# A change to a kernel

A Trainium2 kernel in raw Bass. Each change is traced through the code before it is run; then its result is given, and at the end why.

## The inputs

From the reference program:

~~~python
D_MODEL = 1024
BATCH = 1
SEQ = 512
DEPTH = 2
HEAD_DIM = 64
MEM_LEN = 256
NORM_EPS = 1e-6
Q_BLOCK = 128
NEG_INF = -1e30
FORCE_SCORE = 1e9
NSA_HEADS = 8
NSA_KV_HEADS = 2
NSA_GROUP = NSA_HEADS // NSA_KV_HEADS
NSA_CMP_LEN = 32
NSA_CMP_STRIDE = 16
NSA_SEL_LEN = 64
NSA_TOP_N = 8
NSA_WINDOW = 512
NSA_Q_BLOCK = 64
SWA_HEADS = 8
SWA_KV_HEADS = 2
SWA_GROUP = SWA_HEADS // SWA_KV_HEADS
SWA_WINDOW = 128
MLA_HEADS = 8
MLA_Q_RANK = 256
MLA_KV_RANK = 128
MLA_NOPE_DIM = 64
MLA_ROPE_DIM = 32
MLA_V_DIM = 64
ROPE_THETA = 10000.0
FOX_HEADS = 8
XA_HEADS = 4
N_BRANCH = 4
BRANCH_WIDTH = 512
D_FF = ((8 * D_MODEL + 3 * 256 - 1) // (3 * 256)) * 256
NSA_Q_COLS = NSA_HEADS * HEAD_DIM
NSA_KV_COLS = NSA_KV_HEADS * HEAD_DIM
SWA_Q_COLS = SWA_HEADS * HEAD_DIM
SWA_KV_COLS = SWA_KV_HEADS * HEAD_DIM
FOX_COLS = FOX_HEADS * HEAD_DIM
IN_COLS = sum(IN_SPLITS)
kernel_name = "hybrid_nsa_swa_mla_fox_gated_trunk"
~~~

The reference program's inputs, by name, type and shape:

~~~text
x: float32 [1, 512, 1024]
mem: float32 [1, 256, 1024]
positions: int32 [1, 512]
mix_norm_pre: float32 [2, 1024]
w_in: float32 [2, 1024, 4032]
nsa_cmp_w: float32 [2, 2, 32, 64, 64]
nsa_cmp_pe: float32 [2, 2, 32, 64]
swa_sinks: float32 [2, 8]
mla_q_norm: float32 [2, 256]
mla_w_q_up: float32 [2, 256, 768]
mla_kv_norm: float32 [2, 128]
mla_w_kv_up: float32 [2, 128, 1024]
fox_f_bias: float32 [2, 8]
w_branch: float32 [2, 4, 512, 1024]
w_gate: float32 [2, 4, 1024, 1024]
w_out: float32 [2, 1024, 1024]
mix_norm_post: float32 [2, 1024]
xa_norm_pre: float32 [2, 1024]
xa_mem_norm: float32 [2, 1024]
xa_w_q: float32 [2, 1024, 256]
xa_w_kv: float32 [2, 1024, 512]
xa_w_o: float32 [2, 256, 1024]
xa_norm_post: float32 [2, 1024]
ffn_norm_pre: float32 [2, 1024]
ffn_w_in: float32 [2, 1024, 5632]
ffn_w_out: float32 [2, 2816, 1024]
ffn_norm_post: float32 [2, 1024]
~~~

## The kernel

This version passes the check below. Parts that the changes do not touch are left out, as marked.

~~~python
import math
from contextlib import ExitStack
import concourse.bass as bass
import numpy as np
from concourse import mybir
from concourse.alu_op_type import AluOpType as ALU
F32 = mybir.dt.float32
F32R = mybir.dt.float32r
I32 = mybir.dt.int32
ACT = mybir.ActivationFunctionType
P = 128
S = 512
NT = S // P
D = 1024
KT = D // P
L = 2
M = 256
MT = M // P
EPS = 1e-6
HD = 64
# ... lines 21 to 27 left out
NCP = NC + 1
WINDOW = 128
ROT = 32
# ... lines 31 to 33 left out
FF = ((8 * D + 3 * 256 - 1) // (3 * 256)) * 256
FK = FF // P
# ... lines 36 to 46 left out
    at, out = 0, {}
# ... lines 48 to 55 left out
CHUNKS = [("misc", 1), ("nsa", 10), ("gate0", 8), ("swa", 6), ("br0", 8), ("gate1", 8), ("mla", 3),
          ("br1", 8), ("qup", 8), ("kvup", 8), ("gate2", 8), ("br2", 8), ("fox", 12), ("gate3", 8), ("br3", 8),
          ("wout", 8), ("xkv", 4), ("xq", 2), ("xo", 8), ("ffin", 2 * FK), ("ffout", KT)]
CB, NCH = offsets(CHUNKS)
# ... lines 60 to 64 left out
ITEMS = [("nsa", 4), ("swa", 4), ("mla", 8), ("fox", 8), ("xa", XH)]
IB, NIT = offsets(ITEMS)
OUTS = [("nsa", 4), ("swa", 8), ("mla", 8), ("fox", 8), ("xa", XH)]
# ... lines 68 to 70 left out
NORMS = [("mix_pre", KT), ("mlaq", 2), ("mlakv", 1), ("mix_post", KT), ("xa_pre", KT), ("xa_post", KT),
         ("ffn_pre", KT), ("ffn_post", KT)]
SQB, NSQ = offsets(NORMS)
# ... lines 74 to 79 stand in the diff
SPLIT_INS = [("mix_norm", KT), ("mlaq", 2), ("mlakv", 1), ("mem", KT)]
SIB, NSI = offsets(SPLIT_INS)
assert NU % 2 == 0 and NCH % 2 == 0 and NTN % 2 == 0 and NHD % 2 == 0, (NU, NCH, NTN, NHD)
GAINS = [("mix_pre", KT), ("mix_post", KT), ("xa_pre", KT), ("mem", KT), ("xa_post", KT), ("ffn_pre", KT),
# ... lines 84 to 109 left out
        self.gate, self.filler, self.heads = gate, filler, heads
# ... lines 111 to 153 left out
def build(nc, x, mem, positions, mix_norm_pre, w_in, nsa_cmp_w, nsa_cmp_pe, swa_sinks, mla_q_norm, mla_w_q_up,
# ... lines 155 to 157 left out
    with ctx:
        def sb(name, shape, dt=F32, stack=ctx):
            return stack.enter_context(nc.sbuf_tensor(name, shape, dt))
        def sem(name):
            return ctx.enter_context(nc.semaphore(name))
# ... lines 163 to 167 left out
        h_lo = sb("h_lo", [P, KT, S], F32R)
        wide = sb("wide", [P, KT, S])
        ring = sb("ring", [P, RING, S])
# ... lines 171 to 177 stand in the diff
        mask = sb("mask", [P, S])
        cos_sin = sb("cos_sin", [P, S])
        narrow = sb("narrow", [P, S])
# ... lines 181 to 184 left out
        head_now = sb("head_now", [P, H, 2])
        evac_scale = sb("evac_scale", [P, 2, 12])
        pick = sb("pick", [P, H], F32R)
# ... lines 188 to 193 stand in the diff
        mean_sq = sb("mean_sq", [P, NT])
        mean_part = sb("mean_part", [P, NT])
        rstd = sb("rstd", [P, NT])
        rstd_hi = sb("rstd_hi", [P, NT], F32R)
        rstd_lo = sb("rstd_lo", [P, NT], F32R)
        half_neg = sb("half_neg", [P, NT])
# ... lines 200 to 211 left out
        acc = [ctx.enter_context(nc.psum_tensor(f"acc{k}", [P, S], F32)) for k in range(2)]
        scores = [ctx.enter_context(nc.psum_tensor(f"scores{k}", [P, S], F32)) for k in range(2)]
        turn = [ctx.enter_context(nc.psum_tensor(f"turn{k}", [P, S], F32)) for k in range(2)]
# ... lines 215 to 219 left out
        with ExitStack() as st:
# ... lines 221 to 229 left out
            with ExitStack() as setup:
# ... lines 231 to 238 left out
                mem_ms = sb("mem_ms", [P, 3, MT], F32, setup)
# ... lines 240 to 265 left out
        rstd_rows = squares[:, 0, :]
        SUMS, RBC = scores[0], scores[1]
# ... lines 268 to 274 left out
        acc_free = [sem(f"acc_free{k}") for k in range(2)]
# ... lines 276 to 289 left out
        divided = sem("divided")
        out_high = sem("out_high")
        nsa_out = sem("nsa_out")
# ... lines 293 to 298 stand in the diff
        part_sums = sem("part_sums")
        mean_parted = sem("mean_parted")
        rstd_high = sem("rstd_high")
# ... lines 302 to 313 left out
        pairs_pe = sem("pairs_pe")
# ... lines 315 to 366 left out
        s_mem_rstd = sem("s_mem_rstd")
        s_mem_square = sem("s_mem_square")
        s_mem_mean = sem("s_mem_mean")
# ... lines 370 to 393 left out
            return l * NU + 2 * j + u
        def free_at(l, c, q, j):
# ... lines 396 to 403 stand in the diff
            c += CB[name]
            wait_apart(eng, acc_free[c % 2], free_at(l, c, 1, 0) + 1)
# ... lines 406 to 411 left out
        def units(eng, name, body, first=0, count=None):
# ... lines 413 to 422 left out
        SHAPE = {"misc": (1, KT, P), "nsa": (1, KT, P), "swa": (1, KT, P), "mla": (1, KT, P), "fox": (1, KT, P),
# ... lines 424 to 432 left out
        def _(sp):
# ... lines 434 to 447 left out
            def load(l, name, k, j, src, kts, cols):
                u = UB[name] + k
                sp.wait_ge(w_ready, unit_at(l, u, j) + 1)
                sp.dma_start(slot(u, kts, cols), src).then_inc(w_raw[u % 2], 16)
            sp.wait_ge(s_slot, 1)
            for l in range(L):
# ... lines 454 to 468 left out
                def gate(b):
# ... lines 470 to 482 left out
                for k in range(2):
# ... lines 484 to 486 left out
                    cols = q_up_v[l, :, :, k * 4 * (HD + ROT):(k + 1) * 4 * (HD + ROT)].rearrange(
                        "p k (h c) -> p k h c", h=4)
                    with nc.allow_non_contiguous_dma(reason="rotary halves, exchanged"):
                        for kt in range(QR // P):
                            for to, c in ((HD + ROT, HD + ROT // 2), (HD + 3 * ROT // 2, HD)):
                                sp.dma_start(heads[:, kt, :, to:to + ROT // 2],
                                             cols[:, kt, :, c:c + ROT // 2]).then_inc(turned_raw[k], 16)
                        sp.dma_start(heads[:, 0, :, 0:HD + ROT], cols[:, 0, :, :]).then_inc(turned_raw[k], 16)
                        sp.dma_start(heads[:, 1, :, 0:HD + ROT], cols[:, 1, :, :]).then_inc(w_raw[u % 2], 16)
# ... lines 496 to 519 left out
        def _(pool):
            pool.sem_inc(summed, CREDIT)
# ... lines 522 to 567 left out
            pool.wait_ge(s_masked, 2 * NT)
            for i in range(NT):
                k0, w = SWA.keys(i)
# ... lines 571 to 578 stand in the diff
                    sq = l * NSQ + (SQB[name] + c)
                    pool.wait_ge(squared, sq + 1)
                    if c == 0:
                        nc.gpsimd.tensor_tensor(square_sum[:, :], squares[:, 0, :], zero[:, 0:1].to_broadcast([P, S]),
                                                ALU.add).then_inc(summed, 1)
                    else:
# ... lines 585 to 595 stand in the diff
                for cv in range(2):
                    pool.dma_start(pair_w[cv], nsa_cmp_w[l, cv].rearrange("(m p) d e -> (p d) m e", p=2)).then_inc(
                        pairs_raw, 16)
# ... lines 599 to 607 left out
                pool.wait_ge(w_used, unit_at(l, UB["nsa"] + len(NSA_AT) - 1, 0) + 3)
# ... lines 609 to 625 left out
        def _(act):
# ... lines 627 to 630 left out
            def next_unit(l, name, k, j):
                split_high_part(l, UB[name] + k + 1, j)
            def evac(l, name, k, j, n, out_ap, in_ap=None, func=ACT.Copy, scale=1.0):
# ... lines 634 to 636 left out
                src = acc[c % 2][0:out_ap.shape[0], 0:out_ap.shape[-1]]
                nc.scalar.activation(out_ap, src, func, scale=scale).then_inc(acc_free[c % 2], 1)
            def project(l, name, to, scale=1.0, table=None):
                q = SHAPE[name][0]
                def body(k, j):
                    next_unit(l, name, k, j)
                    for n in range(q):
                        by = scale if table is None else evac_scale[:, table, bass.ds(2 * j + k, 1)]
                        evac(l, name, k, j, n, to(k * q + n, 2 * q * j), scale=by)
# ... lines 646 to 652 stand in the diff
            def split_chunk(l, name, c, dst, src):
                act.wait_ge(split_in, l * NSI + (SIB[name] + c + 1))
                nc.scalar.activation(dst, src, ACT.Copy).then_inc(split_high, 1)
            def gained_chunk(l, name, c):
                dst = gained_hi[c] if name == "mix_pre" else h_hi[:, c, :]
                nc.scalar.activation(dst, trunk[:, c, :], ACT.Copy,
                                     scale=gains[:, bass.ds(l * NG + (GB[name] + c), 1)]).then_inc(split_high, 1)
                square_chunk(l, name, c, trunk[:, c, :])
            def copy_rows(l, name):
                act.wait_ge(rbc_ready, l * NNORM + (NB_OF[name] + 2))
                nc.scalar.activation(rstd_rows, RBC[:, :], ACT.Copy).then_inc(rows_copied, 1)
            def turn_high_part(l, name, n, k, dst, src):
                t = l * NTN + n + (TB[name] + k)
                act.wait_ge(turned, t + 3)
                nc.scalar.activation(dst, src, ACT.Copy).then_inc(turn_high, 1)
# ... lines 668 to 682 left out
            def stage_nsa(l, n):
                wait_chunk_read(act, l, "nsa", 2 + n)
# ... lines 685 to 804 left out
            def gates_ahead(l):
                for k in range(GATES_AHEAD):
                    next_unit(l, "gate0", k, 0)
                    if k == 0:
                        act.wait_ge(w_used, unit_at(l, UB["nsa"] + len(NSA_AT) - 1, 0) + 3)
# ... lines 810 to 832 left out
            def out_chunk(l, name, k, j, n, scale, nm, c):
# ... lines 834 to 836 left out
                nc.scalar.activation(wide[:, c, :], acc[ch % 2][:, :], ACT.Copy, scale=scale).then_inc(acc_free[ch % 2], 1)
# ... lines 838 to 847 left out
            for c in range(KT):
                act.wait_ge(s_pe, c + 1)
                nc.scalar.activation(trunk[:, c, :], turn[c % 2][:, :], ACT.Copy).then_inc(s_act, 1)
            def memory_square(t):
                act.wait_ge(s_mem_in, 16)
                nc.scalar.activation(mem_t[:, t * MT * 2:(t + 1) * MT * 2, :].rearrange("p a b -> p (a b)"), mem_in[:, t, :],
                                     ACT.Square, accum_out=mem_ms[:, 0, t:t + 1]).then_inc(s_mem_square, 1)
            def memory_scaled(t):
                act.wait_ge(s_mem_rstd, 1)
                nc.scalar.activation(mem_in[:, t, :], mem_in[:, t, :], ACT.Copy,
                                     scale=mem_ms[:, 2, t:t + 1]).then_inc(s_mem_scaled, 1)
# ... lines 859 to 867 left out
            for l in range(L):
# ... lines 869 to 872 left out
                for c in range(KT):
                    act.wait_ge(trunk_new, l * NRS + (c + 1))
                    gained_chunk(l, "mix_pre", c)
                    if c == 1:
# ... lines 877 to 887 stand in the diff
                    if l == 0 and k == 0:
                        memory_scaled(0)
# ... lines 890 to 922 left out
                for k in range(2):
# ... lines 924 to 926 left out
                    for n in range(4):
                        c = 4 * k + n
                        act.wait_ge(rope, l * 12 + (6 + c))
                        nc.scalar.activation(proj[0:HD, c, :], acc[(CB["qup"] + c) % 2][0:HD, :], ACT.Copy,
                                             scale=-(HD + ROT) ** -0.5).then_inc(acc_free[(CB["qup"] + c) % 2], 1)
# ... lines 932 to 967 left out
                attend(l, XA, ("v_xa", 2, P, MT))
                for c in range(KT):
                    if c % 4 == 0:
                        next_unit(l, "xo", c // 4, 0)
                    out_chunk(l, "xo", c // 4, 0, c % 4, 1.0, "xa_post", c)
                next_unit(l, "ffin", 0, 0)
                act.wait_ge(w_used, unit_at(l, UB["ffin"], 0) + 2)
# ... lines 975 to 990 stand in the diff
                        if c < KT - 1 or n < 2:
                            next_unit(l, "ffout", 3 * c + n, 0)
                    ch = CB["ffout"] + c
                    act.wait_ge(w_used, unit_at(l, UB["ffout"] + 3 * c + 2, 0) + 3)
                    square_chunk(l, "ffn_post", c, acc[ch % 2][:, :])
                    nc.scalar.activation(wide[:, c, :], acc[ch % 2][:, :], ACT.Copy).then_inc(acc_free[ch % 2], 1)
            for n in range(2 * NT):
                act.wait_ge(s_pe, KT + n + 1)
                nc.scalar.activation(x_tok[:, n // 2, (n % 2) * S:(n % 2 + 1) * S], turn[n % 2][:, :],
                                     ACT.Copy).then_inc(s_act, 1)
        @block.tensor
        def _(pe):
            pe.sem_inc(w_used, CREDIT)
            pe.sem_inc(scored, 4 * NT)
            pe.sem_inc(turned, CREDIT)
            pe.sem_inc(applied, CREDIT)
            pe.sem_inc(rbc_ready, 1)
            def product(dst, lhs, rhs, n, count, last_sem=None, added=0):
                (lh, ll), (rh, rl) = lhs, rhs
                a, b = ((lh, rh), (lh, rl), (ll, rh))[n % 3]
                ins = nc.tensor.matmul(dst, a, b, start=(n == 0 and not added), stop=(n == count - 1))
                if last_sem is not None and n == count - 1:
                    ins.then_inc(last_sem, 1)
                return ins
            def weights(u, kts, cols, kt, c0, width):
                a = kt * cols + c0
                return w_hi[:, u % 2, a:a + width], w_lo[:, u % 2, a:a + width]
            def unit_terms(l, name, k, j, n0, n1, rhs, free=S):
                q, kts, width = SHAPE[name.rstrip("0123")]
                u = UB[name] + k
                per = 3 * kts
                for n in range(n0, n1):
                    m, r = divmod(n, per)
                    c = CB[name] + k * q + m
# ... lines 1025 to 1033 stand in the diff
                unit_terms(l, name, k, j, 0, 3 * q * kts, rhs, free)
            def h_rhs(kt):
                return h_hi[:, kt, :], h_lo[:, kt, :]
            def gained_rhs(kt):
                return gained_hi[kt], gained_lo[kt]
            def y_rhs(kt):
                return y_hi[:, kt, :], y_lo[:, kt, :]
# ... lines 1041 to 1045 left out
            def early_sums(l, name):
                pe.wait_ge(summed, l * NSQ + (SQB[name] + KT + 1))
                token_columns(PART_SUMS, square_sum, part_sums)
            def chunk_sums(l, name, c):
                n = dict(NORMS)[name]
                pe.wait_ge(squared, l * NSQ + (SQB[name] + c + 1))
                for i in range(NT):
# ... lines 1053 to 1058 stand in the diff
                token_columns(SUMS, squares[:, (n - 1) % 2, :], token_sums)
            def spread_rows(l, name):
                pe.wait_ge(rstd_split, l * NNORM + NB_OF[name] + 1)
                for i in range(NT):
                    for m, part in enumerate((rstd_hi, rstd_lo)):
                        ins = nc.tensor.matmul(RBC[:, i * P:(i + 1) * P], part[:, i:i + 1].to_broadcast([P, P]),
                                               ident_r[:, :], start=(m == 0), stop=(m == 1))
                ins.then_inc(rbc_ready, 1)
            def keep_busy(count):
                for _ in range(count):
                    nc.tensor.matmul(o_acc[0][:, :].rearrange("p (t f) -> p t f", t=NT), ident_r[:, :],
                                     ident_r[:, :].unsqueeze(1).to_broadcast([P, NT, P]), start=True, stop=True)
            def spread_rstd(l, name):
# ... lines 1072 to 1076 left out
                else:
                    for c in range(dict(NORMS)[name]):
                        chunk_sums(l, name, c)
                spread_rows(l, name)
                if name in ADDED:
                    keep_busy(10)
            def climb(l, name, first, second, rhs=h_rhs):
                def terms(unit, kt):
                    if kt == 0 or unit is first:
                        pe.wait_ge(split_ready, l * NSP + (SPB[name] + kt + 1))
# ... lines 1087 to 1102 stand in the diff
                    wait_apart(pe, turn_ready, l * NTN + n + (t + 1))
                else:
                    pe.wait_ge(turn_ready, l * NTN + n + (t + 1))
                return turn[t % 2]
            def value_turns(l, name, first, last, src, rows=P, tiles=NT):
                for n in range(first, last):
# ... lines 1109 to 1112 left out
            def attend(l, ps, values, then=None):
# ... lines 1114 to 1119 left out
                def score(s):
                    h, i = divmod(s, NT)
                    k0, w = ps.keys(i)
                    if ps in (SEL, WIN):
                        if s == 0:
                            pe.wait_ge(keys_ready, 2 * l + 1 + (ps is WIN))
# ... lines 1126 to 1179 left out
            def compressed_scores(l, b):
                for i in range(NT):
                    for g in range(GROUP):
                        h = GROUP * b + g
                        if i == 0 and g % 2 == 0:
                            pe.wait_ge(qk_ready, l * NIT + (IB["nsa"] + h // 2 + 1))
# ... lines 1186 to 1232 left out
            def when_split(l, name, rhs):
                waited = set()
                def of_chunk(kt):
                    if kt not in waited:
                        pe.wait_ge(split_ready, l * NSP + (SPB[name] + kt + 1))
                    waited.add(kt)
                    return rhs(kt)
                return of_chunk
            def project(l, name, rhs=h_rhs, free=S, first=0):
                units(pe, name, lambda k, j: whole_unit(l, name, k, j, rhs, free), first,
                      dict(UNITS)[name] - first)
# ... lines 1244 to 1265 left out
            def memory_turns(first):
                pe.wait_ge(s_mem_scaled, MT)
                for n in (first, first + 1):
                    if n >= 2:
                        pe.wait_ge(s_mem, n - 1)
                    for c in (2 * n, 2 * n + 1):
                        for t in range(MT):
                            ins = nc.tensor.transpose(o_acc[n % 2][:, c % 2 * M + t * P:c % 2 * M + (t + 1) * P],
                                                      mem_in[:, t, c * P:(c + 1) * P], ident[:, :])
                    ins.then_inc(s_mem_turned, 1)
# ... lines 1276 to 1282 stand in the diff
                        unit_terms(l, "nsa", k, 0, 12, 24, gained_rhs)
                    else:
                        whole_unit(l, "nsa", k, 0, gained_rhs)
                    if l == 0 and k in (1, 2):
                        memory_turns(2 * k - 2)
                    if k == 2:
                        wait_chunk_read(pe, l, "misc", 0)
# ... lines 1290 to 1375 left out
                keep_busy(6)
                wait_apart(pe, head_done, l * NHD + NHD + 2)
                xo_terms(0, 3, 6)
                xo_terms(1, 3, 6)
                for c in range(2, KT):
# ... lines 1381 to 1387 stand in the diff
                    pe.wait_ge(acc_free[ch % 2], free_at(l, ch, 1, 0))
                    for k, kts in enumerate(FF_UNITS):
                        u = UB["ffout"] + 3 * c + k
                        pe.wait_ge(w_ready, unit_at(l, u, 0) + 3)
                        for kt in range(kts):
                            if c == 0:
                                pe.wait_ge(split_ready, l * NSP + (SPB["ffa"] + kt0 + kt + 1))
                            for m in range(3):
                                ins = product(acc[ch % 2][:, :], weights(u, kts, P, kt, 0, P),
# ... lines 1397 to 1411 left out
        def _(dve):
            dve.sem_inc(w_ready, CREDIT)
            dve.sem_inc(trunk_new, KT)
            dve.sem_inc(rope, 1)
            dve.sem_inc(acc_free[0], 1)
            dve.sem_inc(acc_free[1], 1)
            dve.sem_inc(biased, CREDIT)
            dve.sem_inc(turn_ready, CREDIT)
            dve.sem_inc(head_done, CREDIT)
# ... lines 1421 to 1423 left out
                                        ALU.subtract).then_inc(w_ready, 1)
            def next_unit(l, name, k, j):
# ... lines 1426 to 1432 stand in the diff
                    part = l * len(ADDED) + ADDED.index(name) + 1
                    dve.wait_ge(part_sums, part)
                    nc.vector.tensor_scalar(mean_part[:, :], PART_SUMS[:, 0:NT], 1.0 / width, EPS, ALU.mult,
                                            ALU.add).then_inc(mean_parted, 1)
                if between:
                    next_unit(l, *between[0], 0)
                dve.wait_ge(token_sums, at)
                if added:
                    dve.wait_ge(mean_parted, part)
                    nc.vector.scalar_tensor_tensor(mean_sq[:, :], SUMS[:, 0:NT], 1.0 / width, mean_part[:, :], ALU.mult,
                                                   ALU.add).then_inc(ms_ready, 1)
# ... lines 1444 to 1450 stand in the diff
                nc.vector.tensor_tensor(rstd_lo[:, :], rstd[:, :], rstd_hi[:, :].bitcast(F32),
                                        ALU.subtract).then_inc(rstd_split, 1)
                if between:
                    next_unit(l, *between[1], 0)
                dve.wait_ge(rbc_ready, at + 1)
            def rest_of_chunk(l, name, c, dst, src, high):
                dve.wait_ge(split_high, l * NSP + (SPB[name] + c + 1))
                nc.vector.tensor_tensor(dst, src, high.bitcast(F32), ALU.subtract).then_inc(split_ready, 1)
            def norm(l, name, width, src, hi, lo):
                n = dict(NORMS)[name]
                row_stats(l, name, width)
                for c in range(n + 1):
                    if c < n:
                        if c > 1:
                            dve.wait_ge(split_ready, l * NSP + (SPB[name] + c - 1))
                        nc.vector.scalar_tensor_tensor(work[:, c % 2, :], src(c), gain(l, name, c), RBC[:, :], ALU.mult,
                                                       ALU.mult).then_inc(split_in, 1)
                    if c > 0:
                        rest_of_chunk(l, name, c - 1, lo(c - 1), work[:, (c - 1) % 2, :], hi(c - 1))
            def gained_rest(l, name, c):
                dve.wait_ge(split_high, l * NSP + (SPB[name] + c + 1))
                hi, lo = (gained_hi[c], gained_lo[c]) if name == "mix_pre" else (h_hi[:, c, :], h_lo[:, c, :])
                nc.vector.scalar_tensor_tensor(lo, trunk[:, c, :], gain(l, name, c), hi.bitcast(F32),
                                               ALU.mult, ALU.subtract).then_inc(split_ready, 1)
            def scaled_chunk(l, name, c):
                if c > 1:
                    dve.wait_ge(trunk_new, trunk_at(l, name, c - 2))
                nc.vector.scalar_tensor_tensor(work[:, c % 2, :], wide[:, c, :], gain(l, name, c), RBC[:, :],
                                               ALU.mult, ALU.mult).then_inc(scaled_out, 1)
            def added_chunk(l, name, c):
                dve.wait_ge(scaled_out, l * NRS + (RB[name] + c + 1))
                nc.vector.tensor_tensor(trunk[:, c, :], trunk[:, c, :], work[:, c % 2, :], ALU.add).then_inc(trunk_new, 1)
            def add_to_trunk(l, name, phase, pre=None, between=(), pre_layer=None):
                wait_chunk_read(dve, l, phase, KT - 1)
                of = l if pre_layer is None else pre_layer
                for c in range(KT + 1 if pre is None else KT + 2):
# ... lines 1487 to 1490 left out
                    for at, unit in between:
                        if at == c:
                            split_rest(of, unit, 0)
                    if pre is not None and c > 1:
                        gained_rest(of, pre, c - 2)
# ... lines 1496 to 1502 stand in the diff
                dve.wait_ge(turn_high, t + 1)
                nc.vector.tensor_tensor(dst, bank, high.bitcast(F32), ALU.subtract).then_inc(turn_ready, 1)
            def value_turns(l, name, count, rows, tiles):
                for n in range(count):
                    bank = turn[(TB[name] + n) % 2][0:rows, 0:tiles * P].rearrange("p (t f) -> p t f", t=tiles)
# ... lines 1508 to 1525 left out
            def stage_nsa(l, n):
                dve.wait_ge(q_high, l * NIT + (IB["nsa"] + n + 1))
# ... lines 1528 to 1533 left out
            def compressed_shift(l, b):
# ... lines 1535 to 1538 left out
                nc.vector.tensor_tensor(rows.rearrange("p (t g) c -> p t g c", g=GROUP),
                                        scores[b][:, :].rearrange("p (t g c) -> p t g c", t=NT, g=GROUP),
                                        dist_cmp[:, :, :].unsqueeze(2).to_broadcast([P, NT, GROUP, NCP]),
                                        ALU.add).then_inc(cmp_biased, 1)
# ... lines 1543 to 1547 left out
            def compressed_divide(l, b):
# ... lines 1549 to 1551 left out
                nc.vector.tensor_reduce(total, rows, mybir.AxisListType.X, ALU.add).then_inc(cmp_sum, 1)
# ... lines 1553 to 1556 left out
                nc.vector.tensor_tensor(over.rearrange("p (t g) -> p t g", g=GROUP),
                                        over.rearrange("p (t g) -> p t g", g=GROUP),
                                        coef[:, 0, :, GROUP * b:GROUP * (b + 1)], ALU.mult).then_inc(cmp_gated, 1)
                dve.wait_ge(cmp_gated, at)
                nc.vector.tensor_tensor(rows, rows, over.unsqueeze(2).to_broadcast([P, NT * GROUP, NCP]),
                                        ALU.mult).then_inc(cmp_probs, 1)
            def compressed_rest(l, b):
                turn_rest(l, "cmp", 0, b, p_lo[:, b, :], turn[(TB["cmp"] + b) % 2][:, :], p_hi[:, b, :])
            def block_values(l):
                bank = turn[TB["v_cmp"] % 2]
                dve.wait_ge(turn_high, l * NTN + TB["v_cmp"] + 1)
                for g in range(GROUP):
                    rows, cols = slice(g * NCP, (g + 1) * NCP), slice(g % 2 * HD, (g % 2 + 1) * HD)
# ... lines 1570 to 1607 left out
            def attend(l, ps, values, key_chunk=None):
# ... lines 1609 to 1659 left out
                def out(h):
# ... lines 1661 to 1667 left out
                    dst = y_nsa[rows, h // 2, :]
# ... lines 1669 to 1671 left out
                    nc.vector.tensor_tensor(dst, src, dst, ALU.add).then_inc(head_done, 1)
                def nsa_rest(c):
                    dve.wait_ge(out_high, l * NOUT + (OB["nsa"] + c + 1))
# ... lines 1675 to 1678 left out
                if ps.sink:
                    nc.vector.tensor_copy(head_now[:, :, :], head_sink[:, bass.ds(l * H, H), :])
                    dve.sem_inc(sink_added, 4 * HB[ps.name])
# ... lines 1682 to 1705 left out
            def branch(l, b):
                def body(k, j):
                    next_unit(l, f"br{b}", k, j)
                    for n in range(2):
# ... lines 1710 to 1712 left out
                        if b == 0:
                            dve.wait_ge(x_saved, l * 16 + 16)
                            dst = trunk[:, bass.ds(i, 1), :]
                        else:
                            dst = work[:, n, :]
                        nc.vector.scalar_tensor_tensor(dst, wide[:, bass.ds(i, 1), :], 1.0, acc[c % 2][:, :], ALU.add,
                                                       ALU.mult).then_inc(acc_free[c % 2], 1)
                        if b > 0:
                            dve.wait_ge(acc_free[c % 2], free_at(l, c, 2, j) + 1)
                            m = trunk[:, bass.ds(i, 1), :]
                            nc.vector.tensor_tensor(m, m, dst, ALU.add).then_inc(merged, 1)
                units(dve, f"br{b}", body)
            def project(l, name):
                units(dve, name, lambda k, j: next_unit(l, name, k, j))
            def rotate_key(l):
# ... lines 1728 to 1730 left out
                nc.vector.tensor_tensor(work[TURNED, 0, :], narrow[TURNED, :], cos_sin[TURNED, :],
                                        ALU.mult).then_inc(rope, 1)
# ... lines 1733 to 1735 left out
                nc.vector.tensor_tensor(narrow[R_R:R_END, :], work[R_R:R_END, 0, :], work[R_R:R_END, 1, :],
                                        ALU.add).then_inc(rope, 1)
                dve.wait_ge(rope, at + 3)
                nc.vector.tensor_copy(narrow[R_END:P, :], narrow[R_R:R_END, :]).then_inc(rope, 1)
            def rotated_queries(l):
                for k in range(2):
                    next_unit(l, "qup", k, 0)
                    for n in range(4):
                        c = 4 * k + n
                        wait_chunk(dve, l, "qup", k, 0, n)
                        nc.vector.scalar_tensor_tensor(proj[TURNED, c, :], acc[(CB["qup"] + c) % 2][TURNED, :],
                                                       -(HD + ROT) ** -0.5, cos_sin[TURNED, :], ALU.mult,
                                                       ALU.mult).then_inc(rope, 1)
# ... lines 1749 to 1757 left out
            for i in range(NT):
# ... lines 1759 to 1765 left out
                nc.vector.scalar_tensor_tensor(far, far, -1.0, far, ALU.mult, ALU.max).then_inc(s_dist, 1)
                dve.wait_ge(s_far, 2 * i + 2)
                nc.vector.scalar_tensor_tensor(far_cmp, far_cmp, -1.0, far_cmp, ALU.mult, ALU.max).then_inc(s_dist, 1)
# ... lines 1769 to 1774 left out
            def reduced_angles():
                a, t = ang[r, 0, :], ang[r, 1, :]
                n = 1
                for many in (4096.0, 1.0):
                    dve.wait_ge(s_dve, n)
                    nc.vector.tensor_scalar(t, a, 1.0 / (TWO_PI * many), MAGIC, ALU.mult, ALU.add).then_inc(s_dve, 1)
# ... lines 1781 to 1785 left out
                    for part in two_pi_parts():
                        dve.wait_ge(s_dve, n)
                        nc.vector.scalar_tensor_tensor(a, t, -part * many, a, ALU.mult, ALU.add).then_inc(s_dve, 1)
# ... lines 1789 to 1794 left out
                nc.vector.scalar_tensor_tensor(t, a, -1.0, a, ALU.mult, ALU.max).then_inc(s_dve, 1)
                yield
                dve.wait_ge(s_dve, n + 2)
                nc.vector.tensor_scalar(t, t, -1.0, math.pi / 2, ALU.mult, ALU.add).then_inc(s_reduced, 1)
            for l in range(L):
                if l == 0:
                    split_rest(l, 0, 0)
                    angles = reduced_angles()
                    for c in range(KT):
                        gained_rest(l, "mix_pre", c)
                        if c == 1:
                            next_unit(l, "misc", 0, 0)
                        for _ in range(2):
                            next(angles, None)
                        if c == 6:
                            dve.wait_ge(s_mem_square, MT)
                            nc.vector.tensor_scalar(mem_ms[:, 1, :], mem_ms[:, 0, :], 1.0 / D, EPS, ALU.mult,
                                                    ALU.add).then_inc(s_mem_mean, 1)
                    dve.wait_ge(s_sink, 32)
# ... lines 1814 to 1820 stand in the diff
                def normed_chunk(c):
                    if c > 1:
                        dve.wait_ge(split_ready, l * NSP + (SPB["mix_norm"] + c - 1))
                    nc.vector.scalar_tensor_tensor(work[:, c % 2, :], trunk[:, c, :], gain(l, "mix_pre", c), RBC[:, :],
                                                   ALU.mult, ALU.mult).then_inc(split_in, 1)
                def normed_rest(c):
                    rest_of_chunk(l, "mix_norm", c, h_lo[:, c, :], work[:, c % 2, :], h_hi[:, c, :])
                def block_keys(l):
                    nc.vector.memset(kg32[:, :, NC:NCP], 0.0)
                    nc.vector.memset(vc_feat[:, :, :, NC:NCP], 0.0)
                    for cv in range(2):
                        dve.wait_ge(compressed, 2 * l + cv + 1)
                        for kv in range(KVH):
                            src = o_acc[cv][0:HD, kv * NCP:kv * NCP + NC]
                            pe_sum = o_acc[cv][0:HD, kv * NCP + NC:(kv + 1) * NCP]
                            if cv == 0:
                                ins = nc.vector.tensor_scalar(kg32[:, kv, 0:NC], src, pe_sum, None, ALU.add)
                            else:
                                for g in range(GROUP):
# ... lines 1840 to 1846 stand in the diff
                        stage_nsa(l, 1)
                    if k == 8:
                        compressed_shift(l, 0)
                    if k == 9:
                        compressed_divide(l, 0)
                    by_rows(l, "nsa", k, 0, 0, proj[:, at, :], evac_scale[:, 0, at:at + 1])
                    if k == 1:
                        wait_chunk_read(dve, l, "nsa", 1)
# ... lines 1855 to 1861 left out
                    if k == 5:
                        wait_chunk_read(dve, l, "misc", 0)
# ... lines 1864 to 1867 left out
                    if k == 7:
# ... lines 1869 to 1874 left out
                        nc.vector.tensor_tensor(coef[:, 0, :, :], coef[:, 0, :, :],
                                                row_sees[:, :].unsqueeze(2).to_broadcast([P, NT, H]), ALU.mult).then_inc(
# ... lines 1877 to 1882 left out
                dve.sem_inc(sink_added, 4 * (NHD - HB["mla"]))
# ... lines 1884 to 1897 left out
                nc.vector.tensor_scalar(cum, narrow[R_F:R_F + H, :], f_bias[:, bass.ds(l, 1)], None,
                                        ALU.add).then_inc(forget, 1)
                dve.wait_ge(forget, at + 1)
                nc.vector.scalar_tensor_tensor(logit, cum, -1.0, cum, ALU.mult, ALU.max).then_inc(forget, 1)
# ... lines 1902 to 1908 left out
                nc.vector.tensor_tensor_scan(cum, logit, logit, 0.0, ALU.add, ALU.bypass).then_inc(forget, 1)
# ... lines 1910 to 1919 left out
                for c in range(KT + 1):
                    if c < KT:
                        next_unit(l, "wout", c, 0)
                        dve.wait_ge(split_ready, l * NSP + (SPB["mem"] + c - 1))
                        nc.vector.tensor_scalar(work[:, c % 2, 0:M], m_f32[c // 4][:, c % 4, :], gain(l, "mem", c), None,
                                                ALU.mult).then_inc(split_in, 1)
# ... lines 1926 to 1929 left out
                add_to_trunk(l, "mix_post", "wout", "xa_pre", ((1, UB["xkv"] + 3), (2, UB["xq"]), (3, UB["xq"] + 1)))
                row_stats(l, "xa_pre", D)
                dve.wait_ge(rows_copied, rows_at(l, "xa_pre"))
                for n in range(2):
                    by_rows(l, "xq", n, 0, 0, proj_x[:, n, :], -(HD ** -0.5))
                next_unit(l, "xq", 1, 0)
                wait_chunk_read(dve, l, "xkv", 3)
                attend(l, XA, ("v_xa", 2, P, MT))
                project(l, "xo")
# ... lines 1939 to 1954 stand in the diff
                    dve.wait_ge(ff_gated, l * FK + j + 1)
                    nc.vector.scalar_tensor_tensor(w, w, 0.5, up[:, :], ALU.mult, ALU.mult).then_inc(acc_free[(c + 1) % 2], 1)
                    dve.wait_ge(acc_free[(c + 1) % 2], free_at(l, c + 1, 1, j) + 1)
                    nc.vector.tensor_tensor(w, w, rstd_rows, ALU.mult).then_inc(ff_product, 1)
                    next_unit(l, "ffin", 2, j)
# ... lines 1960 to 1966 stand in the diff
                row_stats(l, "ffn_post", D)
                if l + 1 < L:
                    add_to_trunk(l, "ffn_post", "ffout", "mix_pre", ((1, 0), (3, 1)), l + 1)
# ... lines 1970 to 1988 left out
~~~

## The check

Each version is built for the chip and then run in the instruction-level simulator with its race detector on. The run must end, and the outputs must be finite and agree with the reference within bounds. A version can fail by a data race, a semaphore race, a deadlock, NaN or inf, wrong values, a read of memory that it has not written, or a refusal by the build. The simulator fills memory that was never written with NaN and refuses most reads of bytes that still belong to an earlier tile.

## Change 1, to the kernel above

~~~diff
--- before.py
+++ after.py
@@ -74,6 +74,8 @@
 NB_OF = {name: i for i, (name, _) in enumerate(NORMS)}
 NNORM = len(NORMS)
 ADDED = ("mix_post", "xa_post", "ffn_post")
+PAIRED = ("mix_pre", "xa_pre", "ffn_pre")
+NPAIR = KT // 2 - 1
 SPLITS = [("mix_pre", KT), ("mix_norm", KT), ("mlaq", 2), ("mlakv", 1), ("merged", KT), ("mem", KT), ("xa_pre", KT),
           ("ffn_pre", KT), ("ffa", FK)]
 SPB, NSP = offsets(SPLITS)
@@ -171,7 +173,7 @@
         work, squares = ring[:, 0:2, :], ring[:, 2:4, :]
         ident = sb("ident", [P, P])
         ident_r = sb("ident_r", [P, P], F32R)
-        ones = sb("ones", [P, P])
+        ones = sb("ones", [P, 16])
         dist = sb("dist", [P, (NT * (NT + 1) // 2) * P])
         dist_swa = sb("dist_swa", [P, NT, 2 * P])
         dist_cmp = sb("dist_cmp", [P, NT, NCP])
@@ -188,6 +190,7 @@
         with ExitStack() as norms:
             square_sum = sb("square_sum", [P, S], F32, norms)
         cum_rows = sb("cum_rows", [P, S], F32R)
+        pair_next = sb("pair_next", [P, S])
         row_sees = sb("row_sees", [P, NT])
         gate_tanh = sb("gate_tanh", [P, NT, 3 * H])
         coef = sb("coef", [P, 3, NT, H])
@@ -293,6 +296,8 @@
         head_done = sem("head_done")
         squared = sem("squared")
         summed = sem("summed")
+        paired = sem("paired")
+        pair_used = sem("pair_used")
         ms_ready = sem("ms_ready")
         token_sums = sem("token_sums")
         rstd_ready = sem("rstd_ready")
@@ -396,8 +401,14 @@
             return l * (NCH // 2) + q * j + (c // 2 + 1)
         def trunk_at(l, name, c):
             return l * NRS + KT + (RB[name] + c + 1)
+        pair_sums = (square_sum, pair_next)
+        def pair_at(l, name, m):
+            return (l * len(PAIRED) + PAIRED.index(name)) * NPAIR + m + 1
         def rows_at(l, name):
             return l * 3 + ("mix_pre", "xa_pre", "ffn_pre").index(name) + 1
+        CLIMBED = (CB["misc"], CB["nsa"], CB["ffin"], CB["ffin"] + 1)
+        def chunk_bank(c, j=0):
+            return (turn if c in CLIMBED and isinstance(j, int) and j == 0 else acc)[c % 2]
         def wait_apart(eng, signal, value):
             eng.wait_ge(signal, value)
         def wait_chunk_read(eng, l, name, c):
@@ -571,8 +582,6 @@
                 pool.affine_select(out=dist_swa[:, i, 0:w], in_=dist[:, off(i) + k0:off(i) + k0 + w],
                                    compare_op=ALU.is_gt, fill=BIG, base=WINDOW - i * P + k0, pattern=[[1, w]],
                                    channel_multiplier=-1).then_inc(s_masked, 1)
-            pool.wait_ge(s_mem_mean, 1)
-            pool.tensor_tensor(mem_ms[:, 2, :], mem_ms[:, 1, :], half_neg[:, 0:MT], ALU.pow).then_inc(s_mem_rstd, 1)
             def power(l, name):
                 many = dict(NORMS)[name]
                 for c in range(many - 1 if name in ADDED else 0):
@@ -585,11 +594,21 @@
                         pool.wait_ge(summed, sq + 2)
                         nc.gpsimd.tensor_tensor(square_sum[:, :], square_sum[:, :], squares[:, c % 2, :],
                                                 ALU.add).then_inc(summed, 1)
+                for m in range(NPAIR if name in PAIRED else 0):
+                    pool.wait_ge(squared, l * NSQ + SQB[name] + 2 * m + 2)
+                    if m >= 2:
+                        pool.wait_ge(pair_used, pair_at(l, name, m - 2))
+                    nc.gpsimd.tensor_tensor(pair_sums[m % 2][:, :], squares[:, 0, :], squares[:, 1, :],
+                                            ALU.add).then_inc(paired, 1)
                 n = l * NNORM + NB_OF[name]
                 wait_apart(pool, ms_ready, n + 1)
                 pool.tensor_tensor(rstd[:, :], mean_sq[:, :], half_neg[:, :], ALU.pow).then_inc(rstd_ready, 1)
             for l in range(L):
                 power(l, "mix_pre")
+                if l == 0:
+                    pool.wait_ge(s_mem_mean, 1)
+                    pool.tensor_tensor(mem_ms[:, 2, :], mem_ms[:, 1, :], half_neg[:, 0:MT], ALU.pow).then_inc(s_mem_rstd, 1)
+                    pool.wait_ge(s_mem_rstd, 1)
                 wait_apart(pool, rstd_ready, l * NNORM + (NB_OF["mix_pre"] + 1))
                 pool.wait_ge(s_act, KT)
                 wait_apart(pool, trunk_new, l * NRS + KT)
@@ -646,7 +665,10 @@
                 units(act, name, body)
             def square_chunk(l, name, c, src, scale=1.0):
                 sq = l * NSQ + SQB[name] + c
-                act.wait_ge(summed, sq + (2 if c == 0 else 1))
+                if name not in PAIRED or c == 0:
+                    act.wait_ge(summed, sq + (2 if c == 0 else 1))
+                elif c % 2 == 0:
+                    act.wait_ge(paired, pair_at(l, name, c // 2 - 1))
                 if c == 0:
                     act.wait_ge(rbc_ready, l * NNORM + (NB_OF[name] + 1))
                 nc.scalar.activation(squares[:, c % 2, :], src, ACT.Square, scale=scale).then_inc(squared, 1)
@@ -877,11 +899,13 @@
                         next_unit(l, "misc", 0, 0)
                     if l == 0 and c in (3, 4):
                         memory_square(c - 3)
+                next_unit(l, "nsa", 0, 0)
+                copy_rows(l, "mix_pre")
                 if l == 0:
                     angle_tables()
-                copy_rows(l, "mix_pre")
                 for k in range(len(NSA_AT)):
-                    next_unit(l, "nsa", k, 0)
+                    if k > 0:
+                        next_unit(l, "nsa", k, 0)
                     if k == 1:
                         wait_chunk_read(act, l, "nsa", 0)
                         pair_rows(0)
@@ -975,16 +999,19 @@
                 for c in range(KT):
                     act.wait_ge(trunk_new, trunk_at(l, "xa_post", c))
                     gained_chunk(l, "ffn_pre", c)
+                next_unit(l, "ffin", 1, 0)
                 copy_rows(l, "ffn_pre")
                 def ff(j):
                     c = CB["ffin"]
                     act.wait_ge(acc_free[c % 2], free_at(l, c, 1, j) + 1)
                     nc.scalar.activation(work[:, 1, :], work[:, 0, :], ACT.Tanh, scale=0.5).then_inc(ff_tanh, 1)
-                    next_unit(l, "ffin", 1, j)
+                    if not isinstance(j, int):
+                        next_unit(l, "ffin", 1, j)
                     act.wait_ge(ff_product, l * FK + j + 1)
                     nc.scalar.activation(a_hi[:, bass.ds(j, 1), :], work[:, 0, :], ACT.Copy).then_inc(split_high, 1)
                     next_unit(l, "ffin", 2, j)
-                with act.Fori(0, FK) as j:
+                ff(0)
+                with act.Fori(1, FK) as j:
                     ff(j)
                 for c in range(KT):
                     for n in range(c == 0, 3):
@@ -1025,9 +1052,9 @@
                     if n == 0:
                         pe.wait_ge(w_ready, unit_at(l, u, j) + 3)
                     if r == 0:
-                        pe.wait_ge(acc_free[c % 2], free_at(l, c, q, j))
+                        pe.wait_ge(acc_free[c % 2], free_at(l, c - 2 * (c - 2 in CLIMBED), q, j))
                     cols = P if name == "misc" else q * width
-                    product(acc[c % 2][0:width, 0:free], weights(u, kts, cols, r // 3, m * width, width), rhs(r // 3),
+                    product(chunk_bank(c)[0:width, 0:free], weights(u, kts, cols, r // 3, m * width, width), rhs(r // 3),
                             r, per, w_used if m == q - 1 else part_ready)
             def whole_unit(l, name, k, j, rhs, free=S):
                 q, kts, _ = SHAPE[name.rstrip("0123")]
@@ -1053,6 +1080,12 @@
                     ins = nc.tensor.matmul(SUMS[:, i:i + 1], squares[:, c % 2, i * P:(i + 1) * P], ones[:, 0:1],
                                            start=(c == 0 and i == 0), stop=(c == n - 1 and i == NT - 1))
                 ins.then_inc(token_sums if c == n - 1 else summed, 1)
+            def pair_sums_of(l, name, m):
+                pe.wait_ge(paired, pair_at(l, name, m))
+                for i in range(NT):
+                    ins = nc.tensor.matmul(SUMS[:, i:i + 1], pair_sums[m % 2][:, i * P:(i + 1) * P], ones[:, 0:1],
+                                           start=(m == 0 and i == 0), stop=False)
+                ins.then_inc(pair_used, 1)
             def last_sums(l, name):
                 n = dict(NORMS)[name]
                 pe.wait_ge(squared, l * NSQ + (SQB[name] + n))
@@ -1087,16 +1120,19 @@
                     unit_terms(l, *unit, 0, 3 * kt, 3 * kt + 3, rhs)
                 lag = 2
                 for kt in range(KT):
-                    chunk_sums(l, name, kt)
+                    if kt % 2 == 1 and kt >= 3:
+                        pair_sums_of(l, name, (kt - 3) // 2)
+                    if kt == KT - 1:
+                        chunk_sums(l, name, KT - 2)
+                        chunk_sums(l, name, KT - 1)
                     terms(first, kt)
                     if kt >= lag:
                         terms(second, kt - lag)
                     keep_busy(1)
                 for kt in range(KT - lag, KT):
                     terms(second, kt)
-                spread_rows(l, name)
-                if name == "ffn_pre":
-                    keep_busy(16)
+                if name == "xa_pre":
+                    spread_rows(l, name)
             def turn_bank(l, name, n, k):
                 t = TB[name] + k
                 if name in ("v_cmp", "v_mla"):
@@ -1276,7 +1312,11 @@
             for l in range(L):
                 climb(l, "mix_pre", ("misc", 0), ("nsa", 0), gained_rhs)
                 for k in range(1, len(NSA_AT)):
-                    if k == 8:
+                    if k == 1:
+                        unit_terms(l, "nsa", k, 0, 0, 12, gained_rhs)
+                        spread_rows(l, "mix_pre")
+                        unit_terms(l, "nsa", k, 0, 12, 24, gained_rhs)
+                    elif k == 8:
                         unit_terms(l, "nsa", k, 0, 0, 12, gained_rhs)
                         pe.wait_ge(ng_tanh, l + 1)
                         compressed_scores(l, 0)
@@ -1381,7 +1421,11 @@
                     xo_terms(c, 0, 6)
                 spread_rstd(l, "xa_post")
                 climb(l, "ffn_pre", ("ffin", 0), ("ffin", 1))
-                project(l, "ffin", first=2)
+                unit_terms(l, "ffin", 2, 0, 0, 12, h_rhs)
+                spread_rows(l, "ffn_pre")
+                unit_terms(l, "ffin", 2, 0, 12, 24, h_rhs)
+                whole_unit(l, "ffin", 3, 0, h_rhs)
+                project(l, "ffin", first=4)
                 for c in range(KT):
                     ch = CB["ffout"] + c
                     n = kt0 = 0
@@ -1426,7 +1470,7 @@
                 split_rest(l, UB[name] + k + 1, j)
             def gain(l, name, c):
                 return gains[:, bass.ds(l * NG + (GB[name] + c), 1)]
-            def row_stats(l, name, width, between=()):
+            def row_stats(l, name, width, between=(), early=None):
                 at = l * NNORM + NB_OF[name] + 1
                 added = name in ADDED
                 if added:
@@ -1444,7 +1488,9 @@
                 else:
                     nc.vector.tensor_scalar(mean_sq[:, :], SUMS[:, 0:NT], 1.0 / width, EPS, ALU.mult,
                                             ALU.add).then_inc(ms_ready, 1)
-                dve.sem_inc(summed, 1)
+                dve.sem_inc(summed, 1 + 2 * NPAIR if name in PAIRED else 1)
+                if early is not None:
+                    next_unit(l, *early, 0)
                 dve.wait_ge(rstd_ready, at)
                 nc.vector.tensor_copy(rstd_hi[:, :], rstd[:, :]).then_inc(rstd_high, 1)
                 dve.wait_ge(rstd_high, at)
@@ -1496,7 +1542,7 @@
             def by_rows(l, name, k, j, n, dst, by):
                 c = CB[name] + k * SHAPE[name][0] + n
                 wait_chunk(dve, l, name, k, j, n)
-                nc.vector.scalar_tensor_tensor(dst, acc[c % 2][:, :], by, rstd_rows, ALU.mult,
+                nc.vector.scalar_tensor_tensor(dst, chunk_bank(c)[:, :], by, rstd_rows, ALU.mult,
                                                ALU.mult).then_inc(acc_free[c % 2], 1)
             def turn_rest(l, name, n, k, dst, bank, high):
                 t = l * NTN + n + (TB[name] + k)
@@ -1814,7 +1860,7 @@
                     nc.vector.tensor_copy(head_sink[:, :, 1], sink_row[:, :])
                     nc.vector.tensor_scalar(head_sink[:, :, 0], sink_row[:, :], -1.0, None, ALU.mult)
                     dve.wait_ge(s_scale, 5)
-                row_stats(l, "mix_pre", D)
+                row_stats(l, "mix_pre", D, early=("nsa", 0))
                 dve.wait_ge(rows_copied, rows_at(l, "mix_pre"))
                 by_rows(l, "misc", 0, 0, 0, narrow[:, :], 1.0)
                 dve.wait_ge(s_table, 1)
@@ -1840,7 +1886,8 @@
                                     ins = nc.vector.tensor_scalar(vc_feat[:, kv, g, 0:NC], src, pe_sum, None, ALU.add)
                         ins.then_inc(cmp_keys, 1)
                 for k, at in enumerate(NSA_AT):
-                    next_unit(l, "nsa", k, 0)
+                    if k > 0:
+                        next_unit(l, "nsa", k, 0)
                     if k == 6:
                         block_keys(l)
                         stage_nsa(l, 0)
@@ -1939,16 +1986,17 @@
                 next_unit(l, "ffin", 0, 0)
                 row_stats(l, "xa_post", D)
                 add_to_trunk(l, "xa_post", "xo", "ffn_pre")
-                row_stats(l, "ffn_pre", D)
+                row_stats(l, "ffn_pre", D, early=("ffin", 1))
                 wait_apart(dve, rows_copied, rows_at(l, "ffn_pre"))
                 def ff(j):
                     c = CB["ffin"]
-                    gate, up = acc[c % 2], acc[(c + 1) % 2]
+                    gate, up = chunk_bank(c, j), chunk_bank(c + 1, j)
                     w = work[:, 0, :]
                     dve.wait_ge(split_ready, l * NSP + j + SPB["ffa"])
                     wait_chunk(dve, l, "ffin", 0, j, 0)
                     nc.vector.tensor_tensor(w, gate[:, :], rstd_rows, ALU.mult).then_inc(acc_free[c % 2], 1)
-                    next_unit(l, "ffin", 1, j)
+                    if not isinstance(j, int):
+                        next_unit(l, "ffin", 1, j)
                     dve.wait_ge(ff_tanh, l * FK + j + 1)
                     nc.vector.scalar_tensor_tensor(w, work[:, 1, :], 1.0, w, ALU.add, ALU.mult).then_inc(ff_gated, 1)
                     wait_chunk(dve, l, "ffin", 1, j, 0)
@@ -1960,7 +2008,8 @@
                     dve.wait_ge(split_high, l * NSP + j + (SPB["ffa"] + 1))
                     a = a_hi[:, bass.ds(j, 1), :]
                     nc.vector.tensor_tensor(a_lo[:, bass.ds(j, 1), :], w, a.bitcast(F32), ALU.subtract).then_inc(split_ready, 1)
-                with dve.Fori(0, FK) as j:
+                ff(0)
+                with dve.Fori(1, FK) as j:
                     ff(j)
                 for n in range(1, 3 * KT - 1):
                     next_unit(l, "ffout", n, 0)
~~~

### Trace

**Step 1. The hunks in order.**
- Names `PAIRED`, `NPAIR = KT // 2 - 1` = 3.
- `ones` shrinks from 128 to 16 columns. New `pair_next` [P, S] F32. New semaphores `paired`, `pair_used`.
- Helpers `pair_sums`, `pair_at`, `CLIMBED`, `chunk_bank`: the first two chunks of misc/nsa and of ffin go to `turn`.
- Pool: the `mem_ms` power moves behind `power(0, "mix_pre")`; pair adds enter `power`.
- ACT: `square_chunk` waits on `paired`; `next_unit("nsa", 0)` and `copy_rows` move before `angle_tables`; `ffin` unit 2's split moves ahead, with `ff(0)` peeled.
- PE: an acc_free wait with `c - 2`, `chunk_bank`, `pair_sums_of`, pair sums in `climb`, `spread_rows` moved into nsa 1 and ffin 2, `project(first=4)`.
- DVE: `early`, `sem_inc(summed, 7)`, `by_rows` and `ff` read `chunk_bank`, `ff(0)` peeled.

**Step 2. Are the two `squares` slots overwritten too early?** ACT chunk 0 keeps `act.wait_ge(summed, sq + 2)` and the `rbc_ready` wait on the preceding norm. Chunk 1 has no wait of its own. Chunk 2 waits for `pair_at(l, name, 0)`, chunk 4 for m=1, chunk 6 for m=2. Chunks 3, 5 and 7 wait for nothing, but each follows its even neighbour on the same queue. That neighbour waited for the pair add, which read both slots. Chunk 1's slot was last read by the previous norm, which the `rbc_ready` wait at chunk 0 covers. Chunks 6 and 7 are read by PE, and `copy_rows` overwrites slot 0 only after `rbc_ready`, which follows `token_sums`. No slot is lost.

**Step 3. The pair buffers.** m=0 writes `square_sum`, m=1 `pair_next`, m=2 `square_sum` again after `pair_used` reaches `pair_at(m=0)`. PE reads m=0, 1, 2 at kt=3, 5, 7. The next norm's m=0 needs `squared`, which ACT raised after the previous norm's `rbc_ready`, so PE's older reads are done. The ADDED norms use `square_sum` too, with the same ordering. `pair_at` for layer 1 mix_pre, m=0 is (3+0)*3+1 = 10, after nine increments in layer 0. It agrees.

**Step 4. `square_sum` is in the closed `norms` stack, so can `cum_rows` lie over it?** Both are 2048 bytes per partition, so they probably share an address. The fox stage that uses `cum_rows` lies between mix_pre and mix_post. The new writes fall in mix_pre, xa_pre and ffn_pre, outside that stage, and the norms' chains order them. The exact fox lines are left out. `pair_next` is allocated after `norms` has closed and is its own memory.

**Step 5. Sums in PSUM.** `SUMS` gets `start` at m=0, i=0 and `stop=False` for pairs. Then `chunk_sums(6)` has start false because c is not 0, and chunk 7 ends the group. The three pairs plus 6 and 7 cover all eight chunks once. The terms interleaved between them go to other banks, so no `first_mm` clears `SUMS`.

**Step 6. Count of `summed`.** Formerly PE gave 7 and DVE 1 per paired norm, 8 in all. Now PE gives 1, at chunk 6, and DVE 1+6 = 7, again 8. DVE's increment follows `dve.wait_ge(token_sums, at)`, after PE's chunk 7, so the two increments are ordered. No wait reads the values in between, since the paired chunks above 0 no longer wait on `summed`.

**Step 7. Can the Pool wait deadlock?** In layer 0 ACT's chunk 2 needs Pool's pair 0, and `memory_square` follows at c=3, 4. The old place of `pool.wait_ge(s_mem_mean, 1)` would have closed a cycle; it now stands after `power(0, "mix_pre")`. The chain then runs: PE kt=3 needs pair 0 only; pair 2 needs `pair_used` from kt=3; ACT chunk 6 needs pair 2; DVE's c=6 raises `s_mem_mean`; `row_stats` raises `ms_ready`; Pool raises `s_mem_rstd`; `memory_scaled(0)` runs later on ACT. No cycle. Pool's work between mix_post and xa_pre is left out.

**Step 8. Moved splits and spread.** ACT's `next_unit("nsa", 0)` splits nsa 1 into the slot of misc, which PE finishes in `climb` with no new dependence. DVE does the rest in `early`, before its `rstd_ready` wait. PE then runs terms 0..11 of nsa 1, then `spread_rows` on `rstd_split`, which DVE produces after `early`. `copy_rows` follows, then `angle_tables`, then DVE's `s_table` wait, which comes after by_rows of misc. All progress. For ffn_pre the same holds with ffin 2; ffin 3's split is the end of `ff(0)`, which needs only ffin 0, ffin 1 and `rows_copied`.

**Step 9. Bank bookkeeping.** c=0 and 1 write `turn[0]` and `turn[1]`; c=2 waits `free_at(l, 0)`, meaning everything before chunk 0 was freed, right since chunk 0 never used `acc[0]`. c=4 waits `free_at(l, 4)`, which includes chunk 2. DVE frees chunk 0 before chunk 2 in program order. For ffin, c=CB+2 and CB+3 behave alike, and unit 4 has `c - 2` outside `CLIMBED`.
Does PE's loop call `chunk_bank(c)` without j on c=CB? Only if `units` counted from j=first//2; it is passed `first` and a count less `first`, which fits k starting at 4 and j at 0. The body of `units` is left out. On DVE, `chunk_bank(c, j)` gives `turn` only for the integer 0, so the dynamic trips read `acc`, matching PE.

**Step 10. Are the `turn` banks free when climbed?** In layer 0 ACT copies all eight transposes out of `turn` before its first `gained_chunk`, whose `split_high` leads to `split_ready`, which PE awaits before kt=0. The Trainium skill says ScalarE's queue is strict FIFO, so those reads precede. In ffn_pre the last users are the turns of XA attention and then `PART_SUMS` of xa_post, read before `gained_rest` raises the `split_ready` that PE awaits. In layer 1 `free_at(1, 0)` covers `ff(0)`'s reads.
After misc, could a turn overwrite `turn[1]` before nsa 0 is read? The cmp turns come around k=8 or later, by which time PE's c=5 wait has covered chunk 1. PE's work at k=2 and 3 is partly left out, so this is the weakest place.

**Step 11. Peeled loops and operands.** `ff(0)` omits `next_unit(1, 0)` on both ACT and DVE, each having done it beforehand; trips 1..21 keep it, so units stay in order. `by_rows` and `ff` read one PSUM tensor per instruction. The Pool add reads and writes SBUF only, as the skill demands of GPSIMD.

**Step 12. `ones` and space.** Printed uses take `ones[:, 0:1]`; others are left out. SBUF grows by 2048 - 448 = 1600 bytes per partition; the total cannot be formed.

**Step 13. Weighing.** No printed line breaks. The riskiest new access is PE's write of misc and nsa 0 into `turn`, closed by ACT's copies preceding `gained_chunk` and by the later acc_free waits. The remaining doubt is in hidden turn uses, `units`, `ones` and space. The forecast is that it will pass.

Verdict before the run: it passes the check (chance of passing: 75 in 100).

### Result

The version passed the check.

## Why change 1 passed

A near version failed with a data race:

~~~text
RaceCondition: Serialization hazard (Pool instruction with Q7 core 4 reading SBUF partitions 64-79 then Pool instruction with Q7 core 0 reading SBUF partitions 64-79): the earlier instruction is Pool instruction #88 and engine Pool is only synchronized with Pool instructions through #87 when the current instruction issues; two Q7 cores both reading, or both writing, the same 16 SBUF partitions at the same time can corrupt data and hang the Pool engine (seen on trn2 hardware). Make the Pool engine wait for the earlier instruction's completion before it issues the current one.
Earlier instruction:
[cut]
~~~

From that version to this one:

~~~diff
--- before.py
+++ after.py
@@ -609,4 +609,5 @@
                     pool.wait_ge(s_mem_mean, 1)
                     pool.tensor_tensor(mem_ms[:, 2, :], mem_ms[:, 1, :], half_neg[:, 0:MT], ALU.pow).then_inc(s_mem_rstd, 1)
+                    pool.wait_ge(s_mem_rstd, 1)
                 wait_apart(pool, rstd_ready, l * NNORM + (NB_OF["mix_pre"] + 1))
                 pool.wait_ge(s_act, KT)
~~~

The new Pool order could most easily have broken at the moved power. It now stands after `power(l, "mix_pre")`, so `wait_apart(pool, rstd_ready, ...)` waits for the instruction before it, and only `pool.wait_ge(s_mem_rstd, 1)` waits for the moved power itself.

The near version differs by that line alone. Its message says Pool was synchronized only through #87 when a later instruction issued, while core 4 of #88 could still be reading partitions 64-79 and core 0 of the later one reads the same. Likely #87 is the `rstd` power and #88 the `mem_ms` power. The later instruction is not printed. As its core 0 reads partition 64, an operand of it likely starts there, since cores count from the operand's start.

The rule is the message's: two Q7 cores must not both read, or both write, the same 16 partitions at once. The GPSIMD skill page supports the general point that consecutive Pool instructions are no barrier between cores and that a semaphore wait is. In the kernel before the change the `mem_ms` power stood before `power`, so the `rstd_ready` wait was on a later Pool instruction and likely covered both.

The trace in hindsight. The forecast was right. The recounts hold: `summed` 1 + 7 = 8, `pair_at` 10, 2048 - 448 = 1600 bytes, `ff` trips 1 to 21.

Step 7 came nearest: it followed the `mem_ms` power past `power` and ruled out a deadlock, but never asked whether that power is complete before the next Pool instruction. Step 1 omits the added `pool.wait_ge(s_mem_rstd, 1)`, so the real risk stays unclosed, and step 13 ranks the `turn` writes first.

Steps 4, 9, 10 and 12 rested partly on left-out lines: the `cum_rows` stage, the body of `units`, other `turn` users, other `ones` uses and space. The pass settles these doubts for the build and the simulator only; a chip run is not run.

To carry over. When a Pool instruction is moved behind another whose semaphore the queue waits on, check that a wait or an explicit drain now covers the moved instruction too, before a Pool instruction whose operands start at another partition.
